# A change to a kernel

A Trainium2 kernel in raw Bass for eight cores. Each change is traced through the code before it is run; then its result is given, and at the end why.

## The inputs

From the reference program:

~~~python
D_MODEL = 4096
BATCH = 32
SEQ = 256
DEPTH = 1
DEC_BATCH = 4
DEC_SEQ = 1024
PAST_LEN = 256
GRID_W = 64
N_HEADS = D_MODEL // 512
QK_DIM = 128
V_DIM = 2 * QK_DIM
D_ATT = N_HEADS * V_DIM
D_CONV = D_MODEL - D_ATT
D_MIX = D_ATT + D_CONV
PROJ_W = 3 * D_ATT + 3 * D_CONV
CONV_K = 3
D_FF = 4 * D_MODEL
N_MOD = 6
ROPE_AXIS_DIM = QK_DIM // 2
ROPE_THETA = 10000.0
Q_BLOCK = 128
EPS = 1e-6
kernel_name = 'hybrid_diffattn_shortconv_dit_step'
def setup_inputs(seed: int = 0) -> dict:
    key = jax.random.key(seed)
    ks = jax.random.split(key, 24)
    f32 = jnp.float32
    nrm = lambda k, shp, s: jax.random.normal(k, shp, f32) * s
    return {
        'x_prompt': nrm(ks[0], (BATCH, SEQ, D_MODEL), 1.0),
        'x_sample': nrm(ks[1], (DEC_BATCH, DEC_SEQ, D_MODEL), 1.0),
        'cache_k': nrm(ks[2], (DEC_BATCH, DEPTH, PAST_LEN, N_HEADS, 2, QK_DIM), 1.0),
        'cache_v': nrm(ks[3], (DEC_BATCH, DEPTH, PAST_LEN, N_HEADS, V_DIM), 1.0),
        'c': nrm(ks[4], (DEC_BATCH, D_MODEL), 1.0),
        'c_ctx': nrm(ks[5], (D_MODEL,), 1.0),
        'w_ada': nrm(ks[6], (DEPTH, D_MODEL, N_MOD * D_MODEL), D_MODEL ** -0.5),
        'b_ada': nrm(ks[7], (DEPTH, N_MOD * D_MODEL), 0.01),
        'norm_attn_g': 1.0 + nrm(ks[8], (DEPTH, D_MODEL), 0.02),
        'w_in': nrm(ks[9], (DEPTH, D_MODEL, PROJ_W), D_MODEL ** -0.5),
        'q_norm_g': 1.0 + nrm(ks[10], (DEPTH, QK_DIM), 0.02),
        'k_norm_g': 1.0 + nrm(ks[11], (DEPTH, QK_DIM), 0.02),
        'lambda_q1': nrm(ks[12], (DEPTH, QK_DIM), 0.1),
        'lambda_k1': nrm(ks[13], (DEPTH, QK_DIM), 0.1),
        'lambda_q2': nrm(ks[14], (DEPTH, QK_DIM), 0.1),
        'lambda_k2': nrm(ks[15], (DEPTH, QK_DIM), 0.1),
        'subln_g': 1.0 + nrm(ks[16], (DEPTH, V_DIM), 0.02),
        'conv_w': nrm(ks[17], (DEPTH, CONV_K, D_CONV), CONV_K ** -0.5),
        'w_out': nrm(ks[18], (DEPTH, D_MIX, D_MODEL), D_MIX ** -0.5),
        'norm_mlp_g': 1.0 + nrm(ks[19], (DEPTH, D_MODEL), 0.02),
        'w_mlp_in': nrm(ks[20], (DEPTH, D_MODEL, D_FF), D_MODEL ** -0.5),
        'w_mlp_out': nrm(ks[21], (DEPTH, D_FF, D_MODEL), D_FF ** -0.5),
    }
~~~

## The kernel

This version passes the check below. Parts that the changes do not touch are left out, as marked.

~~~python
import math
from collections import deque
from contextlib import ExitStack
import numpy as np
import concourse.bass as bass
import concourse.mybir as mybir
from concourse.bass_utils import run_bass_kernel_spmd
F32 = mybir.dt.float32
BF16 = mybir.dt.bfloat16
AF = mybir.ActivationFunctionType
ALU = mybir.AluOpType
NCORES = 8
DM = 4096
NH = 8
EPS = 1e-6
LAM_INIT = 0.8 - 0.6 * math.exp(-0.3 * 0)
NW = 4
SCALE = 1.0 / math.sqrt(128.0)
MASKED = -30000.0
ADA0 = 0
WIN0 = 192
WOUT0 = WIN0 + 96
MIN0 = WOUT0 + 32
MOUT0 = MIN0 + 128
NBLK = MOUT0 + 128
V_BADA = 0
V_GATT = 192
V_GMLP = 224
V_QG = 256
V_KG = 257
V_CONV = 258
V_SUB = 306
V_LAM = 308
V_JOIN = 312
V_MASK = 313
NV = 353
NGRAN = 171
class Op:
    __slots__ = ("eng", "fn", "deps", "sig", "dma", "val", "idx")
class Em:
    def __init__(self):
        self.ops = []
        self.kw = {}
        self.kr = {}
    def op(self, eng, fn, r=(), w=(), dma=None, partial=False):
        o = Op()
        o.eng, o.fn, o.dma, o.sig, o.val, o.idx = eng, fn, dma, dma is not None, None, len(self.ops)
        deps = {}
        psr = [k for k in r if k[0] == "ps" and k not in w]
        r = [k for k in r if k[0] != "ps"]
        for k in psr:
            for p in self.kw.get(k, ()):
                deps[p.idx] = p
            for p in self.kr.get(k, ()):
                deps[p.idx] = p
        for k in r:
            for p in self.kw.get(k, ()):
                deps[p.idx] = p
        for k in w:
            for p in self.kw.get(k, ()):
                deps[p.idx] = p
            for p in self.kr.get(k, ()):
                deps[p.idx] = p
        o.deps = [p for p in deps.values() if not (p.eng == "pe" and eng == "pe")]
        for p in o.deps:
            p.sig = True
        for k in r:
            lst = self.kr.setdefault(k, [])
            lst[:] = [q for q in lst if q.dma is not None or q.eng != eng]
            lst.append(o)
        for k in psr:
            self.kr[k] = []
            lst = self.kw.setdefault(k, [])
            lst[:] = [q for q in lst if q.dma is not None or q.eng != eng]
            lst.append(o)
        for k in w:
            self.kr[k] = []
            if partial:
                lst = self.kw.setdefault(k, [])
                lst[:] = [q for q in lst if q.dma is not None or q.eng != eng]
                lst.append(o)
            else:
                self.kw[k] = [o]
        self.ops.append(o)
        return o
def build_program():
    nc = bass.Bass("TRN2", target_bir_lowering=False)
    def din(name, shape):
        return nc.dram_tensor(name, shape, F32, kind="ExternalInput").ap()
    def dout(name, shape):
        return nc.dram_tensor(name, shape, F32, kind="ExternalOutput").ap()
    wblk = din("wblk", [NBLK, 128, 4096])
    xT_d = din("xT", [3, 8, 128, 2048])
    kvc_d = din("kvc", [8, 128, 1024])
    condT = din("condT", [128, 64])
    vecs_d = din("vecs", [128, NV])
    rope_d = din("rope", [2, 128, 1024])
    consts_d = din("consts", [128, 256])
    yT = dout("yT", [3, 32, 128, 512])
    nkT = dout("nkT", [3, 16, 128, 512])
    nv = dout("nv", [1536, 2048])
    x1D = nc.dram_tensor("x1D", [2, 32, 128, 512], F32, kind="Internal").ap()
    mixD = nc.dram_tensor("mixD", [3, 32, 128, 512], BF16, kind="Internal").ap()
    E = Em()
    es = ExitStack()
    def sb(name, shape, dt):
        return es.enter_context(nc.sbuf_tensor("s_" + name, shape, dt))
    PB = sb("PB", [128, NGRAN * 512], BF16)
    PF = PB[:].bitcast(F32)
    WB = [sb(f"WB{i}", [128, 4096], BF16) for i in range(NW)]
# ... lines 111 to 117 left out
    PS = [es.enter_context(nc.psum_tensor(f"ps{i}", [128, 512], F32)) for i in range(8)]
    def gb(g, n=512):
        return PB[:, g * 512: g * 512 + n]
    def gf(g, n=512):
        return PF[:, g * 256: g * 256 + n]
    def KG(g, n=1):
        return [("g", i) for i in range(g, g + n)]
    H = [0, 96, 128]
    QGT = [32, 34]
    RS, T2, SQ, QGB, KN = 36, 38, 40, 41, 42
    QB = [44, 64]
    KB = [50, 70]
    VB = [56, 76]
    VST = 62
    CACHE = [82, 84]
    R0, RZ, T1, MO = 86, 90, 92, 94
    ROPEC, ROPES = 160, 164
    EB = [168, 169, 170]
    CC, CZ, CA = 32, 38, 44
    MST = [50, 53]
    MIX0 = 64
    def vcol(c, n=1):
        return vecs[:, c:c + n]
    def dvv(idx, kc, j):
        c = idx * 64 + kc * 2 + j
        return dv[:, c:c + 1]
    def KD(idx, kc):
        return [("dv", idx, kc)]
    J = [1, 1, 0]
    live = [False] * 8
    freed_at = list(range(8))
    fseq = [8]
    def balloc():
        cand = [b for b in range(8) if not live[b]]
        if not cand:
            raise RuntimeError("no free PSUM bank")
        b = min(cand, key=lambda x: freed_at[x])
        live[b] = True
        return b
    def bfree(b):
        live[b] = False
        freed_at[b] = fseq[0]
        fseq[0] += 1
    def KP(b):
        return ("ps", b)
    def dma(q, out, in_, r, w, key, **kw):
        E.op(q, lambda e: e.dma_start(out=out, in_=in_, **kw), r, w, dma=key)
    def act(out, in_, func, r, w, scale=None, bias=None, partial=False):
        kw = {}
        if scale is not None:
            kw["scale"] = scale
        if bias is not None:
            kw["bias"] = bias
        E.op("act", lambda e: e.activation(out=out, in_=in_, func=func, **kw), r, w, partial=partial)
    def tt(out, in0, in1, op, r, w, partial=False):
        E.op("dve", lambda e: e.tensor_tensor(out=out, in0=in0, in1=in1, op=op), r, w, partial=partial)
    def ts(out, in0, s1, op0, r, w, s2=None, op1=None, partial=False):
        if op1 is None:
            E.op("dve", lambda e: e.tensor_scalar(out=out, in0=in0, scalar1=s1, scalar2=None, op0=op0), r, w,
                 partial=partial)
        else:
            E.op("dve", lambda e: e.tensor_scalar(out=out, in0=in0, scalar1=s1, scalar2=s2, op0=op0, op1=op1), r, w,
                 partial=partial)
    def stt(out, in0, scalar, in1, op0, op1, r, w, partial=False):
        E.op("dve", lambda e: e.scalar_tensor_tensor(out=out, in0=in0, scalar=scalar, in1=in1, op0=op0, op1=op1),
             r, w, partial=partial)
    def cp(eng, out, in_, r, w, partial=False):
        if eng == "dve":
            E.op("dve", lambda e: e.tensor_copy(out=out, in_=in_), r, w, partial=partial)
        else:
            E.op("act", lambda e: e.activation(out=out, in_=in_, func=AF.Copy), r, w, partial=partial)
    def mm(out, lhsT, rhs, start, stop, r, w):
        E.op("pe", lambda e: e.matmul(out, lhsT=lhsT, rhs=rhs, start=start, stop=stop), r, w, partial=True)
    CK = [("c", "vecs")]
    ONES = [("c", "ones")]
    wcnt = [0]
    def wload(wid):
        n = wcnt[0]
        b = n % NW
        wcnt[0] += 1
        dma("pool", WB[b][:], wblk[wid], [], [("WB", b)], ("WB", b), max_dma_last_dim=8192)
        return n
    def wbuf(n):
        assert wcnt[0] - n <= NW
        return n % NW
    gapno = [0]
    timed = {}
    fifo = deque()
    def at(delay, fn):
        timed.setdefault(gapno[0] + delay, []).append(fn)
    def gap():
        gapno[0] += 1
        for fn in timed.pop(gapno[0], []):
            fn()
        n = 2 if len(fifo) > 70 else 1
        for _ in range(n):
            if fifo:
                fn = fifo.popleft()
                if fn is not None:
                    fn()
    def drain():
        while timed or fifo:
            gap()
    def main_unit(wn, rbase):
        bank = balloc()
        for p in range(4):
            kcs = range(8 * p, 8 * p + 8)
            wb = wbuf(wn)
            def fn(e, kcs=kcs):
                last = None
                for kc in kcs:
                    last = e.matmul(PS[bank][:, :], lhsT=WB[wb][:, kc * 128:(kc + 1) * 128], rhs=gb(rbase + kc),
                                    start=(kc == 0), stop=(kc == 31))
                return last
            E.op("pe", fn, [("WB", wb)] + KG(rbase + 8 * p, 8), [KP(bank)], partial=True)
            if p < 3:
                gap()
        return bank
    def v_unit(wba, wbb, cp_):
        bank = balloc()
        hbase = H[cp_ // 2]
        for i in range(2):
            tok = (2 * cp_ + i) % 4 * 128
            for p in range(2):
                kcs = range(16 * p, 16 * p + 16)
                wb = wbuf((wba, wbb)[p])
                def fn(e, kcs=kcs, i=i, tok=tok, wb=wb):
                    last = None
                    for kc in kcs:
                        last = e.matmul(PS[bank][:, i * 256:(i + 1) * 256],
                                        lhsT=gb(hbase + kc)[:, tok:tok + 128],
                                        rhs=WB[wb][:, (kc % 16) * 256:(kc % 16 + 1) * 256],
                                        start=(kc == 0), stop=(kc == 31))
                    return last
                E.op("pe", fn, [("WB", wb)] + KG(hbase + 16 * p, 16), [KP(bank)], partial=True)
                if not (i == 1 and p == 1):
                    gap()
        return bank
    def ada_block(oc):
        grp, kc = oc // 32, oc % 32
        idx = (1, 0, 2, 4, 3, 5)[grp]
        wb = wbuf(wload(ADA0 + oc))
        bank = balloc()
        def fn(e):
            last = None
            for k in range(32):
                last = e.matmul(PS[bank][:, 0:2], lhsT=WB[wb][:, k * 128:(k + 1) * 128],
                                rhs=scT[:, k * 2:k * 2 + 2], start=(k == 0), stop=(k == 31))
            return last
# ... lines 267 to 275 left out
    ada_list = deque(list(range(64, 192)))
    def ada_some():
        if ada_list:
            ada_block(ada_list.popleft())
    def rstd_from(bank, g, n):
        act(gf(g), PS[bank][:, :], AF.Ln, [KP(bank)], KG(g, 2), scale=1.0 / n, bias=EPS)
        bfree(bank)
        act(gf(g), gf(g), AF.Exp, KG(g, 2), KG(g, 2), scale=-0.5)
    def x0g(c):
        return 96 + 2 * c
    def x1g(c):
        return 32 + 2 * c
    def x2g(c):
        return 128 + 2 * c if c < 16 else 64 + 2 * (c - 16)
    def xload(s, g, gran):
        dma("sp", gf(gran, 2048), xT_d[s, g], [], KG(gran, 8), ("xl", s, g))
    def square_step(src, dst, bank, first, last):
        act(gb(dst), gf(src), AF.Square, KG(src, 2), KG(dst))
        mm(PS[bank][:, :], ones_b[:], gb(dst), first, last, KG(dst) + ONES, [KP(bank)])
    def norm_step(src, tmp, dst, idx, kc, s, rsg):
        j = J[s]
        stt(gf(tmp), gf(src), dvv(idx, kc, j), gf(rsg), ALU.mult, ALU.mult, KG(src, 2) + KG(rsg, 2) + KD(idx, kc),
            KG(tmp, 2))
        act(gb(dst), gf(tmp), AF.Identity, KG(tmp, 2) + KD(idx + 1, kc), KG(dst), bias=dvv(idx + 1, kc, j))
    def phase0():
        dma("sp", vecs[:], vecs_d, [], CK, "c0c")
        dma("sp", gf(167, 64), condT, [], KG(167), "c2")
        dma("sp", gf(160, 128), consts_d[:, 0:128], [], KG(160), "c0b")
        dma("pool", ones_b[:], consts_d[:, 0:128], [], ONES, "c3")
        dma("pool", rot_b[:], consts_d[:, 128:256], [], [("c", "rot")], "c4")
        for g in range(8):
            xload(0, g, x0g(4 * g))
        for g in range(8):
            xload(1, g, x1g(4 * g))
        act(scT[:], gf(167, 64), AF.Silu, KG(167), [("c", "scT")])
        tt(sm[:, 0:1], vcol(V_LAM), vcol(V_LAM + 1), ALU.mult, CK, [("sm", 0)])
        tt(sm[:, 1:2], vcol(V_LAM + 2), vcol(V_LAM + 3), ALU.mult, CK, [("sm", 1)])
        b = balloc()
        E.op("pe", lambda e, b=b: e.matmul(PS[b][:, 0:2], lhsT=gf(160, 128), rhs=sm[:, 0:2], start=True, stop=True),
             [("sm", 0), ("sm", 1)] + KG(160), [KP(b)], partial=True)
        act(sm[:, 2:4], PS[b][:, 0:2], AF.Exp, [KP(b)], [("sm", 2)])
        bfree(b)
        tt(sm[:, 4:5], sm[:, 2:3], sm[:, 3:4], ALU.subtract, [("sm", 2)], [("sm", 4)])
        ts(sm[:, 5:6], sm[:, 4:5], -1.0, ALU.mult, [("sm", 4)], [("c", "neglam")], s2=-LAM_INIT, op1=ALU.add)
        ts(sm[:, 6:8], vcol(V_SUB, 2), 1.0 - LAM_INIT, ALU.mult, CK, [("c", "sg")])
        ts(cwm[:, 0:16], vcol(V_CONV, 16), vcol(V_JOIN), ALU.mult, CK, [("c", "cwm")], partial=True)
        ts(cwm[:, 16:32], vcol(V_CONV + 32, 16), vcol(V_JOIN), ALU.mult, CK, [("c", "cwm")], partial=True)
        ts(vcol(V_BADA + 32, 32), vcol(V_BADA + 32, 32), 1.0, ALU.add, CK, [("c", "bada1")], partial=True)
        ts(vcol(V_BADA + 128, 32), vcol(V_BADA + 128, 32), 1.0, ALU.add, CK, [("c", "bada1")], partial=True)
        def pair(kc):
            ada_block(32 + kc)
            ada_block(kc)
        def hpair(kc):
            for s, xg in ((0, x0g(kc)), (1, x1g(kc))):
                norm_step(xg, xg, H[s] + kc, 0, kc, s, (160, 168)[s])
        for s in range(2):
            b = balloc()
            for g in range(8):
                for c in range(4 * g, 4 * g + 4):
                    square_step((x0g, x1g)[s](c), 164 + c % 3, b, c == 0, c == 31)
                if g % 2 == 1:
                    pair(s * 4 + g // 2)
            rstd_from(b, (160, 168)[s], DM)
        for kc in range(8):
            hpair(kc)
        for kc in range(8, 32):
            pair(kc)
            hpair(kc)
            if kc % 4 == 3 and kc >= 19:
                g = (kc - 19) // 4
                xload(2, g, x2g(4 * g))
                xload(2, 4 + g, x2g(16 + 4 * g))
        b = balloc()
        order = [4 * (g + o) + c for g in range(4) for o in (0, 4) for c in range(4)]
        for i, c in enumerate(order):
            square_step(x2g(c), 56 + i % 2, b, i == 0, i == 31)
        rstd_from(b, 168, DM)
        for i in range(2):
            dma("sp", gf((ROPEC, ROPES)[i], 1024), rope_d[i], [], KG((ROPEC, ROPES)[i], 4), ("rope", i))
        for kc in range(32):
            norm_step(x2g(kc), 58 + 2 * (kc % 2), H[2] + kc, 0, kc, 2, 168)
    def qk_stage0(bank, gcol, rope, qg):
        act(gb(SQ), PS[bank][:, :], AF.Square, [KP(bank)], KG(SQ))
        if rope:
            act(gb(QGB), PS[bank][:, :], AF.Copy, [KP(bank)] + CK, KG(QGB), scale=vcol(gcol))
        ts(gf(qg), PS[bank][:, :], vcol(gcol), ALU.mult, [KP(bank)] + CK, KG(qg, 2))
        bfree(bank)
    def qk_stage1(qg, s, outg, nk_i):
        rope = s < 2
        b1 = balloc()
        mm(PS[b1][:, :], ones_b[:], gb(SQ), True, True, KG(SQ) + ONES, [KP(b1)])
        if rope:
            b2 = balloc()
            mm(PS[b2][:, :], rot_b[:], gb(QGB), True, True, KG(QGB) + [("c", "rot")], [KP(b2)])
            tt(gf(qg), gf(qg), gf(ROPEC, 1024)[:, s * 512:(s + 1) * 512], ALU.mult, KG(qg, 2) + KG(ROPEC + 2 * s, 2),
               KG(qg, 2))
            tt(gf(T2), PS[b2][:, :], gf(ROPES, 1024)[:, s * 512:(s + 1) * 512], ALU.mult,
               [KP(b2)] + KG(ROPES + 2 * s, 2), KG(T2, 2))
            bfree(b2)
            tt(gf(qg), gf(qg), gf(T2), ALU.add, KG(qg, 2) + KG(T2, 2), KG(qg, 2))
        act(gf(RS), PS[b1][:, :], AF.Ln, [KP(b1)], KG(RS, 2), scale=1.0 / 128.0, bias=EPS)
        bfree(b1)
        act(gf(RS), gf(RS), AF.Exp, KG(RS, 2), KG(RS, 2), scale=-0.5)
        if nk_i is None:
            tt(gb(outg), gf(qg), gf(RS), ALU.mult, KG(qg, 2) + KG(RS, 2), KG(outg))
        else:
            tt(gf(KN), gf(qg), gf(RS), ALU.mult, KG(qg, 2) + KG(RS, 2), KG(KN, 2))
            cp("act", gb(outg), gf(KN), KG(KN, 2), KG(outg))
            dma("sp", nkT[s, nk_i], gf(KN), KG(KN, 2), [], "nk")
    def att_sample(h, hp, qt, c):
        q_g = QB[hp] + c * 3 + qt
        st = {}
        def kch(i):
            if i < 8:
                g = KB[hp] + c * 3 + i // 4
                vg = VB[hp] + i // 2
                return (gb(g)[:, (i % 4) * 128:(i % 4 + 1) * 128], KG(g), gb(vg)[:, (i % 2) * 256:(i % 2 + 1) * 256],
                        KG(vg))
            g = CACHE[hp]
            return (gb(g)[:, c * 256 + (i - 8) * 128: c * 256 + (i - 7) * 128], KG(g),
                    gb(g + 1)[:, (i - 8) * 256:(i - 7) * 256], KG(g + 1))
        def s_mm(i):
            b = balloc()
            k_, kk, _, _ = kch(i)
            mm(PS[b][:, :], k_, gb(q_g), True, True, kk + KG(q_g), [KP(b)])
            e_ = EB[i % 3]
            for u in range(2):
                act(gb(e_)[:, u * 256:(u + 1) * 256], PS[b][:, u * 256:(u + 1) * 256], AF.Exp, [KP(b)] + CK, KG(e_),
                    scale=SCALE, bias=vcol(V_MASK + i * 4 + 2 * qt + u), partial=(u == 1))
            bfree(b)
        def av(i):
            if i == 0:
                st["b"] = [balloc(), balloc(), balloc()]
            bo0, bo1, bz = st["b"]
            _, _, v_, vk = kch(i)
            e_ = EB[i % 3]
            mm(PS[bo0][:, :], v_[:, 0:128], gb(e_), i == 0, i == 9, vk + KG(e_), [KP(bo0)])
            mm(PS[bo1][:, :], v_[:, 128:256], gb(e_), i == 0, i == 9, vk + KG(e_), [KP(bo1)])
            mm(PS[bz][:, :], ones_b[:], gb(e_), i == 0, i == 9, KG(e_) + ONES, [KP(bz)])
        def step(i):
            def f():
                if i < 10:
                    s_mm(i)
                if i > 0:
                    av(i - 1)
                if i == 10:
                    att_fin(h, qt, c, st["b"])
            return f
        for i in range(11):
            fifo.append(step(i))
        fifo.append(None)
    def att_prompt(h, hp, c):
        q_g = QB[hp] + c * 3 + 2
        k_g = KB[hp] + c * 3 + 2
        st = {}
        def s_mm(i):
            b = balloc()
            for u in range(2):
                mm(PS[b][:, u * 256:(u + 1) * 256], gb(k_g)[:, u * 256 + i * 128: u * 256 + (i + 1) * 128],
                   gb(q_g)[:, u * 256:(u + 1) * 256], True, True, KG(k_g) + KG(q_g), [KP(b)])
            act(gb(EB[i]), PS[b][:, :], AF.Exp, [KP(b)], KG(EB[i]), scale=SCALE)
            bfree(b)
        def av(u):
            if u == 0:
                st["b"] = [balloc(), balloc(), balloc()]
            bo0, bo1, bz = st["b"]
            for i in range(2):
                vg = VB[hp] + 4 + u
                v_ = gb(vg)[:, i * 256:(i + 1) * 256]
                e_ = gb(EB[i])[:, u * 256:(u + 1) * 256]
                for bk, l_, lk in ((bo0, v_[:, 0:128], KG(vg)), (bo1, v_[:, 128:256], KG(vg)), (bz, ones_b[:], ONES)):
                    mm(PS[bk][:, u * 256:(u + 1) * 256], l_, e_, i == 0, i == 1, lk + KG(EB[i]), [KP(bk)])
        def f2():
            av(0)
            av(1)
            att_fin(h, 2, c, st["b"])
        def f1():
            s_mm(0)
            s_mm(1)
        fifo.append(f1)
        fifo.append(f2)
        fifo.append(None)
    def att_fin(h, t, c, banks):
        bo0, bo1, bz = banks
        E.op("dve", lambda e: e.reciprocal(out=gf(RZ), in_=PS[bz][:, :]), [KP(bz)], KG(RZ, 2))
        bfree(bz)
        for jj, bo in enumerate((bo0, bo1)):
            r0 = R0 + 2 * jj
            if c == 0:
                tt(gf(r0), PS[bo][:, :], gf(RZ), ALU.mult, [KP(bo)] + KG(RZ, 2), KG(r0, 2))
            else:
                tt(gf(T1), PS[bo][:, :], gf(RZ), ALU.mult, [KP(bo)] + KG(RZ, 2), KG(T1, 2))
                stt(gf(r0), gf(T1), sm[:, 5:6], gf(r0), ALU.mult, ALU.add, KG(T1, 2) + KG(r0, 2) + [("c", "neglam")],
                    KG(r0, 2))
            bfree(bo)
        if c == 1:
            for jj in range(2):
                act(gb(T1 + jj), gf(R0 + 2 * jj), AF.Square, KG(R0 + 2 * jj, 2), KG(T1 + jj))
            at(4, lambda: att_norm(h, t))
    def att_norm(h, t):
        b = balloc()
        for jj in range(2):
            mm(PS[b][:, :], ones_b[:], gb(T1 + jj), jj == 0, jj == 1, KG(T1 + jj) + ONES, [KP(b)])
        rstd_from(b, RZ, 256)
        for jj in range(2):
            stt(gb(MO + jj), gf(R0 + 2 * jj), sm[:, 6 + jj:7 + jj], gf(RZ), ALU.mult, ALU.mult,
                KG(R0 + 2 * jj, 2) + KG(RZ, 2) + [("c", "sg")], KG(MO + jj))
        dma("sp", mixD[t, 2 * h:2 * h + 2].rearrange("c p t -> p c t"), gb(MO, 1024).rearrange("p (c t) -> p c t", c=2),
            KG(MO, 2), [("mixD", t, 2 * h), ("mixD", t, 2 * h + 1)], "mo")
    ucount = [0]
    def stage_a():
        def qk_epi(bank, isk, c, s, h, hp):
            qg = QGT[ucount[0] % 2]
            ucount[0] += 1
            qk_stage0(bank, V_KG if isk else V_QG, s < 2, qg)
            outg = (KB if isk else QB)[hp] + c * 3 + s
            at(2, lambda: qk_stage1(qg, s, outg, 2 * h + c if isk else None))
            gap()
        def v_epi(bank, h, hp, cp_):
            g = VB[hp] + cp_
            cp("act", gb(g), PS[bank][:, :], [KP(bank)], KG(g))
            cp("dve", gf(VST), PS[bank][:, :], [KP(bank)], KG(VST, 2))
            bfree(bank)
            dma("sp", nv[cp_ * 256:(cp_ + 1) * 256, h * 256:(h + 1) * 256].rearrange("(c p) e -> p c e", p=128),
                gf(VST).rearrange("p (c e) -> p c e", c=2), KG(VST, 2), [], "nv")
            gap()
        def ada_at(n):
            at(n, ada_some)
        def qk_units(h, hp, blocks, wbs, slots):
            for (c, isk), wb in zip(blocks, wbs):
                for s in slots:
                    bank = main_unit(wb, H[s])
                    qk_epi(bank, isk, c, s, h, hp)
        for h in range(NH):
            hp = h % 2
            bl = [(0, False), (1, False), (0, True), (1, True)]
            if h == 0:
                wbs = [wload(WIN0 + i) for i in range(4)]
                qk_units(h, hp, bl, wbs, [0, 1])
                qk_units(h, hp, bl, wbs, [2])
            else:
                for i in range(4):
                    wb = wload(WIN0 + 6 * h + i)
                    for s in range(3):
                        qk_units(h, hp, [bl[i]], [wb], [s])
                        if s == 2:
                            ada_some()
            wba = wload(WIN0 + 6 * h + 4)
            wbb = wload(WIN0 + 6 * h + 5)
            dma("pool", gb(CACHE[hp], 1024), kvc_d[h], [], KG(CACHE[hp], 2), ("kvc", hp), max_dma_last_dim=4096)
            for cp_ in range(6):
                bank = v_unit(wba, wbb, cp_)
                v_epi(bank, h, hp, cp_)
                if h > 0 and cp_ in (1, 3):
                    ada_at(1)
            def enq(h=h, hp=hp):
                for c in range(2):
                    att_prompt(h, hp, c)
                for qt in range(2):
                    for c in range(2):
                        att_sample(h, hp, qt, c)
            at(2, enq)
        for j in range(16):
            last = j == 15
            sl = [1, 2, 0] if last else [0, 1, 2]
            mst = MST[j % 2]
            wb = wload(WIN0 + 48 + 3 * j + 1)
            for s in sl:
                bank = main_unit(wb, H[s])
                cp("act", gf(CC + 2 * s), PS[bank][:, :], [KP(bank)], KG(CC + 2 * s, 2))
                bfree(bank)
                gap()
            ada_at(1)
            wb = wload(WIN0 + 48 + 3 * j + 2)
            for s in sl:
                bank = main_unit(wb, H[s])
                tt(gf(CZ + 2 * s), PS[bank][:, :], gf(CC + 2 * s), ALU.mult, [KP(bank)] + KG(CC + 2 * s, 2),
                   KG(CZ + 2 * s, 2))
                bfree(bank)
                act(gf(CA + 2 * s), gf(CZ + 2 * s), AF.Copy, KG(CZ + 2 * s, 2) + CK, KG(CA + 2 * s, 2),
                    scale=vcol(V_CONV + 16 + j))
                gap()
            ada_at(1)
            z3 = gf(CZ, 1536).rearrange("p (s t) -> p s t", t=256)
            a3 = gf(CA, 1536).rearrange("p (s t) -> p s t", t=256)
            kz, ka = KG(CZ, 6), KG(CA, 6)
            stt(a3[:, :, 1:256], z3[:, :, 0:255], vcol(V_CONV + j), a3[:, :, 1:256], ALU.mult, ALU.add,
                kz + ka + CK, ka)
            stt(a3[:, :, 0:255], z3[:, :, 1:256], vcol(V_CONV + 32 + j), a3[:, :, 0:255], ALU.mult, ALU.add,
                kz + ka + CK, ka)
            stt(a3[:, 1:4, 0:1], z3[:, 0:3, 255:256], cwm[:, j:j + 1], a3[:, 1:4, 0:1], ALU.mult, ALU.add,
                kz + ka + [("c", "cwm")], ka)
            stt(a3[:, 0:3, 255:256], z3[:, 1:4, 0:1], cwm[:, 16 + j:17 + j], a3[:, 0:3, 255:256], ALU.mult, ALU.add,
                kz + ka + [("c", "cwm")], ka)
            wb = wload(WIN0 + 48 + 3 * j)
            for s in sl:
                bank = main_unit(wb, H[s])
                if last:
                    dst = (MIX0, H[1], H[2])[s] + 31
                elif s == 0 and j >= 4:
                    dst = MIX0 + 16 + j
                else:
                    dst = mst + s
                tt(gb(dst), PS[bank][:, :], gf(CA + 2 * s), ALU.mult, [KP(bank)] + KG(CA + 2 * s, 2), KG(dst))
                bfree(bank)
                if dst == mst + s:
                    dma("sp", mixD[s, 16 + j], gb(dst), KG(dst), [("mixD", s, 16 + j)], ("mst", j % 2, s))
                gap()
            if not last:
                ada_at(1)
            if j == 8:
                for q in range(5):
                    mixload(0, MIX0, 4 * q, 4)
    def mixload(s, base, c0, n):
        dma("sp", gb(base + c0, n * 512).rearrange("p (c t) -> p c t", c=n),
            mixD[s, c0:c0 + n].rearrange("c p t -> p c t"), [("mixD", s, c) for c in range(c0, c0 + n)],
            KG(base + c0, n), ("ml", s, c0))
    def acc(m):
        return 2 * m if m < 16 else 32 + 2 * (m - 16)
    XS = [160, 162, 164]
    BSQ = 166
    BT = 167
    BRS = 169
    xsc = [0]
    def norm_mlp(s, dst, c0, c1, src):
        for kc in range(c0, c1):
            norm_step(src(kc), BT if s == 0 else src(kc), dst + kc, 3, kc, s, BRS)
    def stage_b():
        order = [(m, 0) for m in range(4)] + [(m, s) for m in range(4) for s in (1, 2)]
        order += [(m, s) for m in range(4, 28) for s in range(3)]
        order += [(m, 0) for m in range(28, 32)] + [(m, s) for m in range(28, 32) for s in (1, 2)]
        sums = [balloc() for _ in range(3)]
        wbs = {}
        base = [MIX0, H[1], H[2]]
        nused = {}
        xsl = {}
        def xs_load(i):
            if i < len(order) and order[i][1] > 0:
                m, s = order[i]
                g = XS[xsc[0] % 3]
                xsl[i] = (g, xsc[0] % 3)
                xsc[0] += 1
                dma("sp", gf(g), xT_d[s, m // 4][:, (m % 4) * 512:(m % 4 + 1) * 512], [], KG(g, 2), ("xs", xsl[i][1]))
        for g in range(2):
            dma("sp", gf(acc(4 * g), 2048), xT_d[0, g], [], KG(acc(4 * g), 8), ("xa", g))
        for s in (1, 2):
            for q in range(8):
                mixload(s, base[s], 4 * q, 4 if q < 7 else 3)
        for g in range(2, 8):
            dma("sp", gf(acc(4 * g), 2048), xT_d[0, g], [], KG(acc(4 * g), 8), ("xa", g))
        xs_load(0)
        xs_load(1)
        for i, (m, s) in enumerate(order):
            xs_load(i + 2)
            if m not in wbs:
                wbs[m] = wload(WOUT0 + m)
            bank = main_unit(wbs[m], base[s])
            g = acc(m) if s == 0 else xsl[i][0]
            stt(gf(g), PS[bank][:, :], dvv(2, m, J[s]), gf(g), ALU.mult, ALU.add, [KP(bank)] + KG(g, 2) + KD(2, m),
                KG(g, 2))
            bfree(bank)
            act(gb(BSQ), gf(g), AF.Square, KG(g, 2), KG(BSQ))
            if s > 0:
                dma("sp", x1D[s - 1, m], gf(g), KG(g, 2), [("x1D", s, m)], ("xst", xsl[i][1]))
            n = nused.get(s, 0)
            nused[s] = n + 1
            at(2, lambda s=s, n=n: mm(PS[sums[s]][:, :], ones_b[:], gb(BSQ), n == 0, n == 31, KG(BSQ) + ONES,
                                      [KP(sums[s])]))
            if 4 <= m < 27 and s > 0:
                at(1, ada_some)
            if s == 0 and m == 31:
                at(4, lambda: rstd_from(sums[0], BRS, DM))
                for q in range(16):
                    at(6 + q, lambda q=q: norm_mlp(0, MIX0, 2 * q, 2 * q + 2, acc))
            gap()
        drain()
        while ada_list:
            ada_some()
        return sums
    def stage_m(sums):
        h2 = [MIX0, H[2], MIX0]
        AB = H[1]
        TMP = [160, 162]
        XN = [164, 166]
        BRS2 = 169
        ui = [0]
        for s in range(3):
            nxt = s + 1
            def nstep(kc, nxt=nxt):
                if kc == 0:
                    rstd_from(sums[nxt], BRS2, DM)
                g = XN[kc % 2]
                dma("sp", gf(g), x1D[nxt - 1, kc], [("x1D", nxt, kc)], KG(g, 2), ("xn", kc % 2))
                norm_step(g, g, h2[nxt] + kc, 3, kc, nxt, BRS2)
            for grp in range(4):
                for m in range(32):
                    wb = wload(MIN0 + grp * 32 + m)
                    bank = main_unit(wb, h2[s])
                    t = TMP[ui[0] % 2]
                    ui[0] += 1
                    act(gf(t), PS[bank][:, :], AF.Relu, [KP(bank)], KG(t, 2))
                    tt(gb(AB + m), PS[bank][:, :], gf(t), ALU.mult, [KP(bank)] + KG(t, 2), KG(AB + m))
                    bfree(bank)
                    if nxt < 3 and grp == 1:
                        nstep(m)
                for m in range(32):
                    wb = wload(MOUT0 + grp * 32 + m)
                    bank = main_unit(wb, AB)
                    g = acc(m)
                    stt(gf(g), PS[bank][:, :], dvv(5, m, J[s]), gf(g), ALU.mult, ALU.add,
                        [KP(bank)] + KG(g, 2) + KD(5, m), KG(g, 2))
                    bfree(bank)
                    if grp == 3:
                        dma("sp", yT[s, m], gf(g), KG(g, 2), [], ("y", m % 4))
                        if nxt < 3 and m >= 1:
                            xr(nxt, m - 1)
                if grp == 3 and nxt < 3:
                    xr(nxt, 31)
    def xr(s, m):
        g = acc(m)
        dma("sp", gf(g), x1D[s - 1, m], [("x1D", s, m)], KG(g, 2), ("xr", m % 4))
    phase0()
    stage_a()
    sums = stage_b()
    stage_m(sums)
    sem_eng = {k: es.enter_context(nc.semaphore(f"s_{k}")) for k in ("pe", "act", "dve")}
    dma_sems = {}
    dma_cnt = {}
    cnt = {"pe": 0, "act": 0, "dve": 0}
    for o in E.ops:
        if o.dma is not None:
            if o.dma not in dma_sems:
                dma_sems[o.dma] = es.enter_context(nc.semaphore(f"d{len(dma_sems)}"))
# ... lines 709 to 711 left out
        elif o.sig:
            cnt[o.eng] += 1
            o.val = (sem_eng[o.eng], cnt[o.eng])
    per = {k: [o for o in E.ops if o.eng == k] for k in ("pe", "act", "dve", "sp", "pool")}
    block = es.enter_context(nc.Block())
    def replay(eng, ops, final=False):
        waited = {}
        for o in ops:
            for p in o.deps:
                sem, val = p.val
                if waited.get(id(sem), 0) < val:
                    eng.wait_ge(sem, val)
                    waited[id(sem)] = val
            inst = o.fn(eng)
            if o.dma is not None:
                inst.then_inc(o.val[0], 16)
            elif o.sig:
                inst.then_inc(o.val[0], 1)
        if final:
            for k, sem in dma_sems.items():
                eng.wait_ge(sem, dma_cnt[k])
    @block.tensor
    def _(e):
        replay(e, per["pe"])
    @block.scalar
    def _(e):
        replay(e, per["act"])
    @block.vector
    def _(e):
        replay(e, per["dve"])
    @block.gpsimd
    def _(e):
        replay(e, per["pool"])
    @block.sync
    def _(e):
        replay(e, per["sp"], final=True)
    es.close()
    return nc
def _blocks(W):
    K, F = W.shape
    assert K == 4096
    return np.ascontiguousarray(W.reshape(32, 128, F // 128, 128).transpose(2, 1, 0, 3)).reshape(F // 128, 128, 4096)
# ... lines 754 to 792 left out
def _rope_tables(tok):
    f = np.float32
    inv = np.power(f(10000.0), -np.arange(0, 64, 2, dtype=f) / f(64)).astype(f)
    row = (tok // 64).astype(f)
    col = (tok % 64).astype(f)
    ang = np.empty((128, tok.shape[0]), f)
    for p in range(128):
        pos = row if p < 64 else col
        ang[p] = pos * inv[p % 32]
    return np.stack([np.cos(ang).astype(f), np.sin(ang).astype(f)])
def _prompts(c):
    return [c, c + 1] if c % 2 == 0 else list(range(8 + 3 * (c - 1), 8 + 3 * (c - 1) + 6))
# ... lines 805 to 817 left out
        rope = _rope_tables(np.arange(1024))
# ... lines 819 to 827 left out
        rope = np.stack([np.ones((128, 1024), f), np.zeros((128, 1024), f)])
# ... lines 829 to 831 left out
_NC = [None]
# ... lines 833 to 858 left out
~~~

## The check

Each version is built for the chip and then run in the instruction-level simulator with its race detector on. The run must end, and the outputs must be finite and agree with the reference within bounds. A version can fail by a data race, a semaphore race, a deadlock, NaN or inf, wrong values, a read of memory that it has not written, or a refusal by the build. The simulator fills memory that was never written with NaN and refuses most reads of bytes that still belong to an earlier tile. The race detector takes semaphore waits and drains, with what follows from them, as order. Queue order serves between TensorE's matmuls and transposes, except in the row-tile case below; on another engine it does not order a compute instruction's write after an earlier compute instruction's read, whatever the distance. It also counts as data races, when nothing orders them, two engines on one PSUM bank and 32-partition quadrant, reads included; two matmuls from different row tiles of one tiling mode into one bank and quadrant; and two Pool instructions in which different Q7 cores both read or both write the same 16 partitions, the cores being counted from each operand's start partition. A wait on an engine's compute instruction covers its earlier compute instructions. Most reads of SBUF or PSUM bytes last written under another tensor's name are refused, padding included.

## Change 1, to the kernel above

~~~diff
--- before.py
+++ after.py
@@ -42,7 +42,7 @@
         self.ops = []
         self.kw = {}
         self.kr = {}
-    def op(self, eng, fn, r=(), w=(), dma=None, partial=False):
+    def op(self, eng, fn, r=(), w=(), dma=None, partial=False, half=False):
         o = Op()
         o.eng, o.fn, o.dma, o.sig, o.val, o.idx = eng, fn, dma, dma is not None, None, len(self.ops)
         deps = {}
@@ -61,7 +61,7 @@
                 deps[p.idx] = p
             for p in self.kr.get(k, ()):
                 deps[p.idx] = p
-        o.deps = [p for p in deps.values() if not (p.eng == "pe" and eng == "pe")]
+        o.deps = [p for p in deps.values() if not (p.eng == eng and (eng == "pe" or (half and p.dma is None)))]
         for p in o.deps:
             p.sig = True
         for k in r:
@@ -162,13 +162,13 @@
         return ("ps", b)
     def dma(q, out, in_, r, w, key, **kw):
         E.op(q, lambda e: e.dma_start(out=out, in_=in_, **kw), r, w, dma=key)
-    def act(out, in_, func, r, w, scale=None, bias=None, partial=False):
+    def act(out, in_, func, r, w, scale=None, bias=None, partial=False, half=False):
         kw = {}
         if scale is not None:
             kw["scale"] = scale
         if bias is not None:
             kw["bias"] = bias
-        E.op("act", lambda e: e.activation(out=out, in_=in_, func=func, **kw), r, w, partial=partial)
+        E.op("act", lambda e: e.activation(out=out, in_=in_, func=func, **kw), r, w, partial=partial, half=half)
     def tt(out, in0, in1, op, r, w, partial=False):
         E.op("dve", lambda e: e.tensor_tensor(out=out, in0=in0, in1=in1, op=op), r, w, partial=partial)
     def ts(out, in0, s1, op0, r, w, s2=None, op1=None, partial=False):
@@ -343,17 +343,29 @@
             hpair(kc)
             if kc % 4 == 3 and kc >= 19:
                 g = (kc - 19) // 4
+                if kc == 31:
+                    first4.extend(wload(WIN0 + i) for i in range(4))
+                    for i in range(2):
+                        dma("sp", gf((ROPEC, ROPES)[i], 1024), rope_d[i], [], KG((ROPEC, ROPES)[i], 4), ("rope", i))
                 xload(2, g, x2g(4 * g))
                 xload(2, 4 + g, x2g(16 + 4 * g))
-        b = balloc()
+                if kc > 19:
+                    sq2(8 * (g - 1), 8 * g)
+        for i in range(24, 32, 2):
+            fifo.append(lambda i=i: sq2(i, i + 2))
+        fifo.append(lambda: rstd_from(x2bank[0], 168, DM))
+        for k in range(24):
+            fifo.append(lambda k=k: [norm_step(x2g(kc), X2T[kc % 3], H[2] + kc, 0, kc, 2, 168)
+                                     for kc in range(k * 32 // 24, (k + 1) * 32 // 24)])
+    first4 = []
+    x2bank = []
+    X2T = [56, 58, 60]
+    def sq2(a, b):
+        if not x2bank:
+            x2bank.append(balloc())
         order = [4 * (g + o) + c for g in range(4) for o in (0, 4) for c in range(4)]
-        for i, c in enumerate(order):
-            square_step(x2g(c), 56 + i % 2, b, i == 0, i == 31)
-        rstd_from(b, 168, DM)
-        for i in range(2):
-            dma("sp", gf((ROPEC, ROPES)[i], 1024), rope_d[i], [], KG((ROPEC, ROPES)[i], 4), ("rope", i))
-        for kc in range(32):
-            norm_step(x2g(kc), 58 + 2 * (kc % 2), H[2] + kc, 0, kc, 2, 168)
+        for i in range(a, b):
+            square_step(x2g(order[i]), 62 + i % 2, x2bank[0], i == 0, i == 31)
     def qk_stage0(bank, gcol, rope, qg):
         act(gb(SQ), PS[bank][:, :], AF.Square, [KP(bank)], KG(SQ))
         if rope:
@@ -376,12 +388,14 @@
         act(gf(RS), PS[b1][:, :], AF.Ln, [KP(b1)], KG(RS, 2), scale=1.0 / 128.0, bias=EPS)
         bfree(b1)
         act(gf(RS), gf(RS), AF.Exp, KG(RS, 2), KG(RS, 2), scale=-0.5)
+        at(2, lambda: qk_stage2(qg, s, outg, nk_i))
+    def qk_stage2(qg, s, outg, nk_i):
         if nk_i is None:
             tt(gb(outg), gf(qg), gf(RS), ALU.mult, KG(qg, 2) + KG(RS, 2), KG(outg))
         else:
             tt(gf(KN), gf(qg), gf(RS), ALU.mult, KG(qg, 2) + KG(RS, 2), KG(KN, 2))
-            cp("act", gb(outg), gf(KN), KG(KN, 2), KG(outg))
             dma("sp", nkT[s, nk_i], gf(KN), KG(KN, 2), [], "nk")
+            at(1, lambda: cp("act", gb(outg), gf(KN), KG(KN, 2), KG(outg)))
     def att_sample(h, hp, qt, c):
         q_g = QB[hp] + c * 3 + qt
         st = {}
@@ -401,7 +415,7 @@
             e_ = EB[i % 3]
             for u in range(2):
                 act(gb(e_)[:, u * 256:(u + 1) * 256], PS[b][:, u * 256:(u + 1) * 256], AF.Exp, [KP(b)] + CK, KG(e_),
-                    scale=SCALE, bias=vcol(V_MASK + i * 4 + 2 * qt + u), partial=(u == 1))
+                    scale=SCALE, bias=vcol(V_MASK + i * 4 + 2 * qt + u), partial=(u == 1), half=(u == 1))
             bfree(b)
         def av(i):
             if i == 0:
@@ -416,12 +430,12 @@
             def f():
                 if i < 10:
                     s_mm(i)
-                if i > 0:
-                    av(i - 1)
-                if i == 10:
+                if i > 1:
+                    av(i - 2)
+                if i == 11:
                     att_fin(h, qt, c, st["b"])
             return f
-        for i in range(11):
+        for i in range(12):
             fifo.append(step(i))
         fifo.append(None)
     def att_prompt(h, hp, c):
@@ -457,8 +471,9 @@
         fifo.append(None)
     def att_fin(h, t, c, banks):
         bo0, bo1, bz = banks
-        E.op("dve", lambda e: e.reciprocal(out=gf(RZ), in_=PS[bz][:, :]), [KP(bz)], KG(RZ, 2))
+        act(gf(RZ), PS[bz][:, :], AF.Ln, [KP(bz)], KG(RZ, 2))
         bfree(bz)
+        act(gf(RZ), gf(RZ), AF.Exp, KG(RZ, 2), KG(RZ, 2), scale=-1.0)
         for jj, bo in enumerate((bo0, bo1)):
             r0 = R0 + 2 * jj
             if c == 0:
@@ -469,14 +484,18 @@
                     KG(r0, 2))
             bfree(bo)
         if c == 1:
-            for jj in range(2):
-                act(gb(T1 + jj), gf(R0 + 2 * jj), AF.Square, KG(R0 + 2 * jj, 2), KG(T1 + jj))
-            at(4, lambda: att_norm(h, t))
-    def att_norm(h, t):
+            at(3, att_square)
+            at(5, att_sums)
+            at(7, lambda: att_norm(h, t))
+    def att_square():
+        for jj in range(2):
+            act(gb(T1 + jj), gf(R0 + 2 * jj), AF.Square, KG(R0 + 2 * jj, 2), KG(T1 + jj))
+    def att_sums():
         b = balloc()
         for jj in range(2):
             mm(PS[b][:, :], ones_b[:], gb(T1 + jj), jj == 0, jj == 1, KG(T1 + jj) + ONES, [KP(b)])
         rstd_from(b, RZ, 256)
+    def att_norm(h, t):
         for jj in range(2):
             stt(gb(MO + jj), gf(R0 + 2 * jj), sm[:, 6 + jj:7 + jj], gf(RZ), ALU.mult, ALU.mult,
                 KG(R0 + 2 * jj, 2) + KG(RZ, 2) + [("c", "sg")], KG(MO + jj))
@@ -510,7 +529,7 @@
             hp = h % 2
             bl = [(0, False), (1, False), (0, True), (1, True)]
             if h == 0:
-                wbs = [wload(WIN0 + i) for i in range(4)]
+                wbs = first4
                 qk_units(h, hp, bl, wbs, [0, 1])
                 qk_units(h, hp, bl, wbs, [2])
             else:
@@ -518,16 +537,14 @@
                     wb = wload(WIN0 + 6 * h + i)
                     for s in range(3):
                         qk_units(h, hp, [bl[i]], [wb], [s])
-                        if s == 2:
-                            ada_some()
+                        if s == 1 or (s == 0 and i < 3):
+                            ada_at(1)
             wba = wload(WIN0 + 6 * h + 4)
             wbb = wload(WIN0 + 6 * h + 5)
             dma("pool", gb(CACHE[hp], 1024), kvc_d[h], [], KG(CACHE[hp], 2), ("kvc", hp), max_dma_last_dim=4096)
             for cp_ in range(6):
                 bank = v_unit(wba, wbb, cp_)
                 v_epi(bank, h, hp, cp_)
-                if h > 0 and cp_ in (1, 3):
-                    ada_at(1)
             def enq(h=h, hp=hp):
                 for c in range(2):
                     att_prompt(h, hp, c)
@@ -544,8 +561,9 @@
                 bank = main_unit(wb, H[s])
                 cp("act", gf(CC + 2 * s), PS[bank][:, :], [KP(bank)], KG(CC + 2 * s, 2))
                 bfree(bank)
+                if s != sl[2]:
+                    ada_at(1)
                 gap()
-            ada_at(1)
             wb = wload(WIN0 + 48 + 3 * j + 2)
             for s in sl:
                 bank = main_unit(wb, H[s])
@@ -554,8 +572,9 @@
                 bfree(bank)
                 act(gf(CA + 2 * s), gf(CZ + 2 * s), AF.Copy, KG(CZ + 2 * s, 2) + CK, KG(CA + 2 * s, 2),
                     scale=vcol(V_CONV + 16 + j))
+                if s != sl[2]:
+                    ada_at(1)
                 gap()
-            ada_at(1)
             z3 = gf(CZ, 1536).rearrange("p (s t) -> p s t", t=256)
             a3 = gf(CA, 1536).rearrange("p (s t) -> p s t", t=256)
             kz, ka = KG(CZ, 6), KG(CA, 6)
@@ -580,12 +599,13 @@
                 bfree(bank)
                 if dst == mst + s:
                     dma("sp", mixD[s, 16 + j], gb(dst), KG(dst), [("mixD", s, 16 + j)], ("mst", j % 2, s))
+                if s == sl[1]:
+                    ada_at(1)
                 gap()
-            if not last:
-                ada_at(1)
             if j == 8:
                 for q in range(5):
                     mixload(0, MIX0, 4 * q, 4)
+                dma("sp", gf(acc(28), 2048), xT_d[0, 7], [], KG(acc(28), 8), ("xa", 7))
     def mixload(s, base, c0, n):
         dma("sp", gb(base + c0, n * 512).rearrange("p (c t) -> p c t", c=n),
             mixD[s, c0:c0 + n].rearrange("c p t -> p c t"), [("mixD", s, c) for c in range(c0, c0 + n)],
@@ -597,13 +617,10 @@
     BT = 167
     BRS = 169
     xsc = [0]
-    def norm_mlp(s, dst, c0, c1, src):
-        for kc in range(c0, c1):
-            norm_step(src(kc), BT if s == 0 else src(kc), dst + kc, 3, kc, s, BRS)
     def stage_b():
-        order = [(m, 0) for m in range(4)] + [(m, s) for m in range(4) for s in (1, 2)]
-        order += [(m, s) for m in range(4, 28) for s in range(3)]
-        order += [(m, 0) for m in range(28, 32)] + [(m, s) for m in range(28, 32) for s in (1, 2)]
+        order = [(m, 0) for m in range(28, 32)] + [(m, s) for m in range(28, 32) for s in (1, 2)]
+        order += [(m, s) for m in range(24) for s in range(3)]
+        order += [(m, 0) for m in range(24, 28)] + [(m, s) for m in range(24, 28) for s in (1, 2)]
         sums = [balloc() for _ in range(3)]
         wbs = {}
         base = [MIX0, H[1], H[2]]
@@ -616,17 +633,16 @@
                 xsl[i] = (g, xsc[0] % 3)
                 xsc[0] += 1
                 dma("sp", gf(g), xT_d[s, m // 4][:, (m % 4) * 512:(m % 4 + 1) * 512], [], KG(g, 2), ("xs", xsl[i][1]))
-        for g in range(2):
-            dma("sp", gf(acc(4 * g), 2048), xT_d[0, g], [], KG(acc(4 * g), 8), ("xa", g))
+        xs_load(4)
+        xs_load(5)
         for s in (1, 2):
             for q in range(8):
                 mixload(s, base[s], 4 * q, 4 if q < 7 else 3)
-        for g in range(2, 8):
+        for g in range(7):
             dma("sp", gf(acc(4 * g), 2048), xT_d[0, g], [], KG(acc(4 * g), 8), ("xa", g))
-        xs_load(0)
-        xs_load(1)
         for i, (m, s) in enumerate(order):
-            xs_load(i + 2)
+            if i > 3:
+                xs_load(i + 2)
             if m not in wbs:
                 wbs[m] = wload(WOUT0 + m)
             bank = main_unit(wbs[m], base[s])
@@ -641,16 +657,14 @@
             nused[s] = n + 1
             at(2, lambda s=s, n=n: mm(PS[sums[s]][:, :], ones_b[:], gb(BSQ), n == 0, n == 31, KG(BSQ) + ONES,
                                       [KP(sums[s])]))
-            if 4 <= m < 27 and s > 0:
-                at(1, ada_some)
-            if s == 0 and m == 31:
-                at(4, lambda: rstd_from(sums[0], BRS, DM))
-                for q in range(16):
-                    at(6 + q, lambda q=q: norm_mlp(0, MIX0, 2 * q, 2 * q + 2, acc))
+            if s == 0 and m == 27:
+                at(3, lambda: rstd_from(sums[0], BRS, DM))
+                for q in range(32):
+                    at(5 + q * 4 // 5, lambda q=q: norm_step(acc(q), MIX0 + 30 if q % 2 and q < 29 else BT, MIX0 + q,
+                                                             3, q, 0, BRS))
             gap()
         drain()
-        while ada_list:
-            ada_some()
+        assert not ada_list
         return sums
     def stage_m(sums):
         h2 = [MIX0, H[2], MIX0]
@@ -678,6 +692,8 @@
                     bfree(bank)
                     if nxt < 3 and grp == 1:
                         nstep(m)
+                    if s > 0 and grp == 0:
+                        xr(s, m)
                 for m in range(32):
                     wb = wload(MOUT0 + grp * 32 + m)
                     bank = main_unit(wb, AB)
@@ -686,14 +702,10 @@
                         [KP(bank)] + KG(g, 2) + KD(5, m), KG(g, 2))
                     bfree(bank)
                     if grp == 3:
-                        dma("sp", yT[s, m], gf(g), KG(g, 2), [], ("y", m % 4))
-                        if nxt < 3 and m >= 1:
-                            xr(nxt, m - 1)
-                if grp == 3 and nxt < 3:
-                    xr(nxt, 31)
+                        dma("sp", yT[s, m], gf(g), KG(g, 2), [], ("y", m))
     def xr(s, m):
         g = acc(m)
-        dma("sp", gf(g), x1D[s - 1, m], [("x1D", s, m)], KG(g, 2), ("xr", m % 4))
+        dma("sp", gf(g), x1D[s - 1, m], [("x1D", s, m)], KG(g, 2), ("xr", m))
     phase0()
     stage_a()
     sums = stage_b()
~~~

### Trace

1. The hunks in order.
- `Em.op`/`act`: new `half` flag drops same-engine non-DMA deps; used on the `u == 1` Exp in `att_sample.s_mm` (granule `EB[i % 3]`, bank `b`).
- `phase0`: at `kc == 31` four `wload`s into `first4` and rope DMAs (granules 160–167); `sq2` (scratch 62/63, bank `x2bank[0]`); fifo gets 4 `sq2`, 1 `rstd_from(.., 168)`, 24 norm items (tmp 56/58/60, dst `H[2] + kc`).
- `qk_stage2` at +2 gaps, `cp` of `KN` at +1 more.
- `av(i - 2)`, 12 steps.
- `att_fin`: Ln/Exp into `RZ`; `att_square`, `att_sums`, `att_norm` at +3, +5, +7 (`T1`, `RZ`, `R0`, `MO`).
- `stage_a`: `wbs = first4`; `ada_at(1)` moved; xload into `acc(28)` at `j == 8`.
- `stage_b`: new order, loads, norm steps with tmp `MIX0 + 30` or `BT`; `assert not ada_list`.
- `stage_m`: `xr` in grp 0; semaphore keys `("y", m)`, `("xr", m)`.

2. `wbuf` with `first4`. At `kc == 31`, `pair(31)` runs before the four loads, so they are n..n+3 and `wcnt = n+4`. Head 0's q/k units and the fifo items issue no `wload`, so `wcnt[0] - n <= NW` holds with 4. For `h > 0` at most two ada loads follow a block load; in the V phase `wbb` is followed by none. In the conv loop each block sees at most two. The assert holds.

3. Ada count. `ada_list` has 128 entries. Heads 1–7: 4 (`s == 1`) + 3 (`s == 0, i < 3`) = 7 each, 49. Conv: 2 + 2 + 1 = 5 per `j`, 80. Total 129 ≥ 128, so the list is empty before `stage_b` reads `dvv(2, ..)` and the assert passes. The tail of `ada_block` is left out.

4. Slot 2 in `phase0`. `sq2(8(g-1), 8g)` at kc 23, 27, 31 covers order 0–23, each loaded four trips earlier; 24–31 follow from the fifo after the kc 31 loads. Granules 62/63 are `x1g(15)`, consumed at `hpair(15)`. Rope overwrites 160–167 after `hpair(31)` read `gf(160)`; the keys carry that wait. Does `norm_step` into `H[2] + kc` = 128+kc destroy unread x2? `x2g(c)` = 128+2c for c < 16; dst 128+kc belongs to chunk kc//2, already read. The fifo holds 29 items, one per gap; the eight units of slots 0, 1 give 32 gaps, so slot 2 starts after the last item. Items run at gaps 1–29; head 0 writes `QB`/`KB` 44, 45, 47, 48, 50, 51, 53, 54 and 32–43, none in 56–63, 64–95 or 128–159. No overlap.

5. `qk_stage2` timing. With `qk_stage0` at gap n: stage1 at n+2, stage2 at n+4, `cp` at n+5. `qk_epi` gaps once, the next `main_unit` three times, so the next stage0 follows gap n+4 and uses the other `QGT`. The next stage1 rewrites `RS` at n+6, the next `KN` write is at n+8. Both come after their readers. Attention is enqueued after six V units, well past n+5.

6. `av(i - 2)`. Step i writes `EB[i % 3]` then reads `EB[(i-2) % 3]`: step 2 writes slot 2, reads 0; step 3 writes 0 (read in step 2), reads 1; step 11 reads `EB[0]` from `s_mm(9)`. Three slots suffice.

7. `half`. The `u == 0` Exp waits on the score matmul and on PE readers of `e_`. The `u == 1` Exp: `kw[("ps", b)]` still lists the PE matmul, so that wait stays (already met). It loses the wait on the `u == 0` Exp and on earlier ACT entries. The two write columns 0:256 and 256:512 of `e_` and read disjoint halves on the same engine. Is a write-after-read left open? Readers of `EB` are PE; granules 168/169 were read by DVE in `norm_step`. The `u == 0` op waited on those before it in the ACT stream, and `replay` emits the wait on the engine ahead of both. Earlier ACT writes of `e_` are waited on by `u == 0`, which is non-partial. `av` then waits on `kw[e_]`, which the partial branch reduces to the `u == 1` op, and a wait covers earlier instructions of the engine. Closed by the `u == 0` waits.

8. Fifo rate. Per head `enq` adds 2×3 + 4×13 = 58 items. A head has 12×4 + 6×4 = 72 gaps, so the fifo is empty before the next `enq`, and 58 ≤ 70 keeps `n = 1`. The double rate is never entered.

9. `att_square`/`att_sums`/`att_norm` against following items. In `gap()` timed functions run before the fifo item. Let `att_fin(c == 1)` run at gap G. Prompt items: f1, f2, None, f1, f2 (G), None (G+1), then sample qt 0, c 0 steps 0–11 at G+2..G+13. Its `att_fin` writes `RZ`, `R0` at G+13, after `att_norm` at G+7. Sample qt 0, c 1 finishing at G: None at G+1, next fin at G+13. The last sample item ends at item 57; the next head's first `f2` comes 72+2 gaps after the previous `enq`, 17 gaps later. `T1` is read by `stt` at G, rewritten at G+3, read at G+5. The order is sound.

10. Ln/Exp for 1/z. `z` is a sum of exponentials over unmasked keys; the mask values are in `_core_inputs`, left out. With z positive the pair gives 1/z to within a few hundred ULP per the Trainium skill, "ScalarE: Activation LUTs". `bfree(bz)` follows the only read.

11. PSUM banks. Peak in `stage_a`: main 1, attention 3, score 1, qk stage1 2 transient, ada or `att_sums` 1 transient. Timed functions free before returning, so at most 1 + 3 + 2. `x2bank` lives only until gap 5. Eight suffice.

12. Tail of `stage_a`. `acc(28)` = 32 + 24 = 56, granules 56–63. At `j == 8`, head 7's attention (`hp = 1`: 64–81, 84–85) ended by about gap 67 of the conv loop, j = 5; 56–63 were `VB[0]`/`VST`. Conv uses 32–55 (`MST` 50–55). Free. Writes to `MIX0 + 16 + j` start at 84 after j = 4's 60th gap: the last item sits at conv gap 1 + 57 = 58 or earlier, and `CACHE[1]` is last read then. Head 7's `enq` fires at conv gap 2 and pops in that gap, so step 11 of the last group (item 57) is gap 58; `av(8)`, `av(9)` read granule 85, and 84 is read by `s_mm(9)` at gap 56. j = 4 spans gaps 49–60; the third block's s = 0 unit takes gaps 57–59 and writes 84 after 59. Granule 85 is written at j = 5. This holds by three gaps. `R0` (86) is written at j = 6, gap 83, after `att_norm` at 65.

13. `stage_b`. `xs_load(4)`, `(5)` then i+2 from i = 4 covers every s > 0 entry; entries for `(24..27, 0)` are skipped, and slot reuse three loads later follows the `stt` in program order. Loads of `acc(0..27)` cover granules 0–55, after all conv readers. After `(27, 0)` at gap n: last sum matmul n+2, rstd n+3, norm steps n+5..n+29 write `MIX0 + q`, no longer read since s = 0 is done. Tmp `MIX0 + 30` spans 94–95 in fp32, used for odd q ≤ 27 at n+26; q = 30, 31 write there at n+29. `BT` is 167–168, `BRS` 169–170. Consistent.

14. `stage_m`. `xr(s, m)` in grp 0 waits on the `("y", m)` store through `KG(g, 2)` and precedes the first `stt` on `acc(m)`. Semaphores grow by 56 − 0 extra beyond replacing 8: 64 − 8 = 56. Count of keys: 5 consts, 24 xl, 4 WB, 2 rope, nk, nv, mo 3, kvc 2, mst ≤ 6, ml 21, xa 8, xs/xst 6, xn 2, y/xr 64 = 147, plus 3 engines = 150. The Trainium skill, "Trainium Kernel Development and Optimization", gives 256 per core; how many the builder reserves it does not say.

15. Weighing. No certain fault appeared. The riskiest new access is the `half` Exp into `EB`, closed by the `u == 0` op's waits on `KG(e_)`; the write of granule 84 clears its last reader narrowly. The residual doubt is the semaphore total of 150. The version should pass.

Verdict before the run: it passes the check (chance of passing: 72 in 100).

### Result

The version passed the check. It also gave the right result on a Trainium2 chip.

## Why change 1 passed

A near version failed with a semaphore race:

~~~text
SemaphoreRace: SP (I-66013) waits for semaphore $186 d83 >= 16, which can be met by SP (I-65950) (incremented it to 16) and also by SP (I-66006) (incremented it to 128): on hardware the wait may pass after either.
~~~

From that version to this one:

~~~diff
--- before.py
+++ after.py
@@ -703,8 +703,8 @@
                     bfree(bank)
                     if grp == 3:
-                        dma("sp", yT[s, m], gf(g), KG(g, 2), [], ("y", m % 4))
+                        dma("sp", yT[s, m], gf(g), KG(g, 2), [], ("y", m))
     def xr(s, m):
         g = acc(m)
-        dma("sp", gf(g), x1D[s - 1, m], [("x1D", s, m)], KG(g, 2), ("xr", m % 4))
+        dma("sp", gf(g), x1D[s - 1, m], [("x1D", s, m)], KG(g, 2), ("xr", m))
     phase0()
     stage_a()
~~~

The exposed place is the move of `xr` into `if s > 0 and grp == 0: xr(s, m)`. The load into `acc(m)` waits for the `yT` store that reads it, and all 32 stores of the previous slot are now issued before the first load. With `("y", m % 4)` eight stores share one semaphore, with values 16 to 128.

Counting keys in order of first use gives 83 before the first `y` key, so `d83` is likely `("y", 0)`. I-66013 is then likely the wait of `xr(1, 0)`, I-65950 the store of m = 0, and I-66006 the store of m = 28 (8 × 16 = 128).

The rule is in the message and in the Trainium skill, "DMA: Bandwidth & Descriptors". With several DMAs in flight on one semaphore, a later one's increments can fill the count before the first has landed.

The starting kernel also had `m % 4`. There `xr(nxt, m - 1)` made SP wait for store m − 1 before issuing store m + 3, the next on that key.

`("y", m)` leaves one store in flight per semaphore. `("xr", m)` does the same for the loads. Keeping `m % 4` on `xr` alone likely races the same way (not run).

The trace in hindsight. Step 14 held the deciding line, the wait on the `("y", m)` store, but weighed the new keys only as a count. The passing run settles that 150 semaphores fit.

Step 12's gap arithmetic is false, though its conclusion stands. Each `j` takes 36 gaps, so "j = 4 spans gaps 49–60" should read 145–180. Granule 84 is written after gap 171, a margin of 115, not "three gaps". "gap 83" is 243. "j = 5" for the end of attention is j = 1. Step 15's "narrowly" falls with these.

Step 9's "72+2 gaps" is 73; its 17 stands.

Steps 3 and 10 rested on left-out lines (`ada_block`, `_core_inputs`). Step 10's "few hundred ULP" is the cited page's figure for Exp.

To carry over. When a change moves the waiter on a DMA later, count how many DMAs on the same semaphore key are issued before that wait. More than one in flight calls for a semaphore per buffer, unless the wait counts them all, or each increment it leaves out is ordered after the wait or after the increments it counts.
